# A change to a kernel

A Trainium2 kernel in Tile. Each change is traced through the code before it is run; then its result is given, and at the end why.

## The inputs

From the reference program:

~~~python
D_MODEL = 1024
BATCH = 1
SEQ = 512
DEPTH = 1
N_META = 16
GDN_HEADS = 8
GDN_DK = 128
GDN_DV = 128
CONV_WIDTH = 4
CHUNK = 64
ATT_HEADS = 8
ATT_KV_HEADS = 2
ATT_HD = 128
ATT_GROUP = ATT_HEADS // ATT_KV_HEADS
IDX_HEADS = 8
IDX_HD = 64
TOPK_MAX = 256
Q_BLOCK = 128
ROPE_THETA = 10000.0
D_FF = 4 * D_MODEL
EPS = 1e-6
GDN_QK_W = GDN_HEADS * GDN_DK
GDN_V_W = GDN_HEADS * GDN_DV
ATT_Q_W = ATT_HEADS * ATT_HD
ATT_KV_W = ATT_KV_HEADS * ATT_HD
SPLITS = (GDN_QK_W, GDN_QK_W, GDN_V_W, GDN_V_W, GDN_HEADS, GDN_HEADS,
          ATT_Q_W, ATT_KV_W, ATT_KV_W, IDX_HEADS * IDX_HD, IDX_HD, IDX_HEADS,
          D_MODEL, D_MODEL)
N_IN = sum(SPLITS)
kernel_name = "hybrid_gdn_dsa_gated_block"
_drawn_inputs = setup_inputs
def setup_inputs(seed: int = 0) -> dict:
    key = jax.random.key(seed)
    ks = jax.random.split(key, 20)
    f32 = jnp.float32
    def nrm(k, shape, scale):
        return jax.random.normal(k, shape, f32) * scale
    def gain(k, shape):
        return 1.0 + 0.02 * jax.random.normal(k, shape, f32)
    dt = jnp.exp(jax.random.uniform(ks[5], (DEPTH, GDN_HEADS), f32, math.log(1e-3), math.log(1e-1)))
    return {
        "x": jax.random.normal(ks[0], (BATCH, SEQ, D_MODEL), f32),
        "meta_tokens": nrm(ks[1], (N_META, D_MODEL), 1.0),
        "pre_mix_norm": gain(ks[2], (DEPTH, D_MODEL)),
        "w_in": nrm(ks[3], (DEPTH, D_MODEL, N_IN), D_MODEL ** -0.5),
        "conv_w": nrm(ks[4], (DEPTH, CONV_WIDTH, 2 * GDN_QK_W + GDN_V_W), CONV_WIDTH ** -0.5),
        "a_log": jnp.log(jax.random.uniform(ks[6], (DEPTH, GDN_HEADS), f32, 1.0, 16.0)),
        "dt_bias": jnp.log(jnp.expm1(dt)),
        "gdn_norm": gain(ks[7], (DEPTH, GDN_DV)),
        "w_branch_gdn": nrm(ks[8], (DEPTH, GDN_V_W, D_MODEL), GDN_V_W ** -0.5),
        "w_branch_dsa": nrm(ks[9], (DEPTH, ATT_Q_W, D_MODEL), ATT_Q_W ** -0.5),
        "w_out": nrm(ks[10], (DEPTH, D_MODEL, D_MODEL), D_MODEL ** -0.5),
        "post_mix_norm": gain(ks[11], (DEPTH, D_MODEL)),
        "pre_mlp_norm": gain(ks[12], (DEPTH, D_MODEL)),
        "w_up": nrm(ks[13], (DEPTH, D_MODEL, D_FF), D_MODEL ** -0.5),
        "w_down": nrm(ks[14], (DEPTH, D_FF, D_MODEL), D_FF ** -0.5),
        "post_mlp_norm": gain(ks[15], (DEPTH, D_MODEL)),
    }
def setup_inputs(seed=0):
    import zlib
    import numpy as np
    out = dict(_drawn_inputs(seed))
    spreads = {}
    factors = {'gdn_norm': 3.797, 'post_mix_norm': 3.79, 'pre_mlp_norm': 13.824, 'post_mlp_norm': 17.705}
    for name, (base, spread) in spreads.items():
        noise = np.random.default_rng([zlib.crc32(name.encode()), seed]).standard_normal(out[name].shape)
        drawn = base * np.exp(spread * noise) if base else spread * noise
        out[name] = __import__('jax').numpy.asarray(drawn.astype(out[name].dtype))
    for name, factor in factors.items():
        out[name] = (out[name] * factor).astype(out[name].dtype)
    return out
~~~

## The kernel

This version passes the check below. Parts that the changes do not touch are left out, as marked.

~~~python
import math
from contextlib import ExitStack
import numpy as np
import concourse.bass as bass
import concourse.tile as tile
from concourse import mybir
from concourse._compat import with_exitstack
F32 = mybir.dt.float32
F32R = mybir.dt.float32r
I32 = mybir.dt.int32
AF = mybir.ActivationFunctionType
ALU = mybir.AluOpType
AX = mybir.AxisListType
PSUM = bass.MemoryType.PSUM
DRAM = bass.MemoryType.DRAM
P = 128
D = 1024
KT = D // P
NM = 16
L = 512
T = NM + L
HT = T // 2
NH = 8
NT = L // P
DFF = 4096
EPS = 1e-6
BIG = 1e30
TOPK = 128
IDX_H = 8
IDX_D = 64
S4 = {"a": 4 * T, "b": 4 * L}
@with_exitstack
def hybrid_block(ctx: ExitStack, tc: tile.TileContext, io: dict, dbg=None):
    nc = tc.nc
    V, S, G, TE = nc.vector, nc.scalar, nc.gpsimd, nc.tensor
    def pool(name, bufs=1, stack=ctx, **kw):
        return stack.enter_context(tc.tile_pool(name=name, bufs=bufs, **kw))
    def f(ap):
        return ap.bitcast(F32)
    cst = pool("cst")
    wp = pool("wp")
    wk = pool("wk")
# ... lines 43 to 49 left out
    def ptile(name, p=None):
        return (p or pp).tile([P, 512], F32, tag="ps", name=name)
    def stile(name):
        return ptile(name, sp)
    def const(name, shape, dt=F32, tag=None):
        return cst.tile(shape, dt, tag=tag or name, name=name)
    ident = const("ident", [P, P])
    G.memset(ident, 0.0)
    G.affine_select(ident, ident, pattern=[[-1, P]], compare_op=ALU.not_equal, fill=1.0, base=0, channel_multiplier=1)
    tri1 = wk.tile([P, 2, P], F32, tag="tb", name="tri1", bufs=2)
    tri, ones = tri1[:, 0, :], tri1[:, 1, :]
    one = const("one", [P, 1])
    G.memset(one, 1.0)
    G.memset(ones, 1.0)
    G.affine_select(tri, ones, pattern=[[1, P]], compare_op=ALU.is_ge, fill=0.0, base=0, channel_multiplier=-1)
    gT = const("gT", [P, KT])
    nc.sync.dma_start(gT, io["preT"])
# ... lines 67 to 72 left out
    def wload(src, n, name):
        raw = wp.tile([P, 1024], F32, tag="raw", name=f"raw_{name}", bufs=2)
        nc.sync.dma_start(raw[:, :n], src)
        hi = wp.tile([P, 1024], F32R, tag="hl", name=f"hi_{name}", bufs=5)
        lo = wp.tile([P, 1024], F32R, tag="hl", name=f"lo_{name}", bufs=5)
        S.copy(hi[:, :n], raw[:, :n])
        V.tensor_tensor(lo[:, :n], raw[:, :n], f(hi[:, :n]), ALU.subtract)
        return hi, lo
    def rsqrt(out, a, shape, tag):
        p, n = shape
        y, t, h = (wk.tile([P, 40], F32, tag=f"rs_{x}", name=f"{x}_{tag}")[:p, :n] for x in "yth")
# ... lines 84 to 86 left out
        for it in range(3):
            if n == 1:
                V.scalar_tensor_tensor(t, y, y, h, ALU.mult, ALU.mult)
            else:
                V.tensor_tensor(t, y, y, ALU.mult)
                V.tensor_tensor(t, t, h, ALU.mult)
            V.scalar_tensor_tensor(out if it == 2 else y, t, 1.5, y, ALU.add, ALU.mult)
    def negabs(out, a):
        V.tensor_scalar(out.bitcast(I32), a.bitcast(I32), -(2**31), None, ALU.bitwise_or)
    def tokcols(t):
        return (0, NM) if t == 0 else (NM + (t - 1) * P, P)
    nhi = npool.tile([P, KT, T], F32R, name="nhi")
    nlo = npool.tile([P, KT, T], F32R, name="nlo")
    rb = const("rb", [P, T])
    sqs = wk.tile([P, T], F32, tag="ca", name="sqs", bufs=2)
    xr_ = slots.tile([P, KT, T], F32, tag="s1", name="xr")
    for k in range(KT):
# ... lines 104 to 107 left out
        sq = sqs if k == 0 else wk.tile([P, T], F32, tag="ca", name=f"xsq{k}", bufs=2)
        S.activation(sq, xr, AF.Square)
        S.activation(nhi[:, k, :], xr, AF.Copy, scale=gT[:, k : k + 1])
        V.scalar_tensor_tensor(nlo[:, k, :], xr, gT[:, k : k + 1], f(nhi[:, k, :]), ALU.mult, ALU.subtract)
        if k:
            V.tensor_tensor(sqs, sqs, sq, ALU.add)
    def token_scales():
        ssn = stile("ssn")
        rn_a = const("rn_a", [P, 5])
        rn = const("rn", [P, 5])
        V.memset(rn_a, 1.0)
        for t in range(5):
            c, n = tokcols(t)
            TE.matmul(ssn[:n, t : t + 1], sqs[:, c : c + n], one, start=True, stop=True)
        V.tensor_scalar(rn_a[:, 1:5], ssn[:, 1:5], 1.0 / D, EPS, ALU.mult, ALU.add)
        V.tensor_scalar(rn_a[:NM, 0:1], ssn[:NM, 0:1], 1.0 / D, EPS, ALU.mult, ALU.add)
        rsqrt(rn, rn_a, (P, 5), "n")
        def rows():
            pb, pc = stile("pb"), stile("pc")
            for t in range(5):
                c, n = tokcols(t)
                dg = wk.tile([P, P], F32, tag="cb", name=f"dg{t}", bufs=2)
                V.tensor_scalar(dg[:n, :n], ident[:n, :n], rn[:n, t : t + 1], None, ALU.mult)
                if t:
                    TE.matmul(pb[:, c - NM : c - NM + n], ones, dg, start=True, stop=True)
                else:
                    TE.matmul(pc[:, :n], ones[:n, :], dg[:n, :n], start=True, stop=True)
            S.copy(rb[:, :NM], pc[:, :NM])
            S.copy(rb[:, NM:], pb)
        return rn, rows
    def proj_a(w, name, moving=None, m=P, full=True):
        hi, lo = w
        mh, ml, base = moving if moving is not None else (nhi, nlo, 0 if full else NM)
        parts = [(ptile(f"pa_{name}_{i}"), c, HT) for i, c in enumerate((0, HT))] if full else [(ptile(f"pa_{name}"), 0, L)]
        for pt, c, n in parts:
            for k in range(KT):
                ws, ms = slice(k * m, (k + 1) * m), slice(base + c, base + c + n)
                TE.matmul(pt[:m, :n], hi[:, ws], mh[:, k, ms], start=(k == 0), stop=False)
                TE.matmul(pt[:m, :n], hi[:, ws], ml[:, k, ms], start=False, stop=False)
                TE.matmul(pt[:m, :n], lo[:, ws], mh[:, k, ms], start=False, stop=(k == KT - 1))
        return parts
    misc = const("misc", [96, T])
    G.memset(misc[64:96, :], 0.0)
    for pt, c, n in proj_a(w_misc, "misc", m=88):
        S.copy(misc[:88, c : c + n], pt[:88, :n])
    scp = stile("scp")
    for t in range(1, 5):
        c, n = tokcols(t)
# ... lines 156 to 164 left out
    def small(name, n=5):
        return const(name, [P, n, NH])
# ... lines 167 to 184 left out
    V.scalar_tensor_tensor(gg, gg, -1.0, ea.rearrange("p (o h) -> p o h", o=1).to_broadcast([P, 5, NH]), ALU.mult, ALU.mult)
    gcp = stile("gcp")
    g4 = gg[:, 1:5, :].rearrange("p a b -> p (a b)")
    TE.matmul(gcp[:, 8:40], tri, g4, start=True, stop=True)
    TE.matmul(gcp[:NM, 0:8], tri[:NM, :NM], gg[:NM, 0, :], start=True, stop=True)
    TE.matmul(gcp[:, 48:80], ones, g4, start=True, stop=True)
    TE.matmul(gcp[:NM, 40:48], ones[:NM, :NM], gg[:NM, 0, :], start=True, stop=True)
    gc, gl = small("gc"), small("gl")
    for dst, o in ((gc, 0), (gl, 40)):
# ... lines 194 to 196 left out
    egc, egl, kts = small("egc"), small("egl"), small("kts")
    S.activation(egc, gc, AF.Exp)
    S.activation(egl, gl, AF.Exp)
    V.tensor_tensor(kts, gl, gc, ALU.subtract)
    S.activation(kts, kts, AF.Exp)
    gtp = stile("gtp")
    TE.transpose(gtp[:32, 0:P], gc[:, 1:5, :].rearrange("p a b -> p (a b)"), ident)
    TE.transpose(gtp[:NH, P : P + NM], gc[:NM, 0, :], ident[:NM, :NM])
    gts = wk.tile([32, P + NM], F32, tag="cb", name="gts", bufs=2)
    V.tensor_copy(gts[:, 0:P], gtp[:32, 0:P])
    V.tensor_copy(gts[:NH, P : P + NM], gtp[:NH, P : P + NM])
    gcd = dr.tile([32, P], F32, name="gcd")
    gcdm = dr.tile([NH, NM], F32, name="gcdm")
    G.dma_start(gcd, gts[:, 0:P])
    G.dma_start(gcdm, gts[:NH, P : P + NM])
    egts = wk.tile([P, T], F32, tag="cb", name="egts", bufs=2)[:32, :P]
    last_exp = S.activation(egts, gts[:, 0:P], AF.Exp)
    egcd = dr.tile([32, P], F32, name="egcd")
    E = slots.tile([P, 32, P], F32, tag="s2", name="E")
    for h in range(NH):
        G.dma_start(E[:, 4 * h : 4 * h + 4, :], gcd.rearrange("(o j h) c -> h o j c", o=1, h=NH)[h].broadcast_to([P, NT, P]))
    G.dma_start(egcd, egts)
    zsp = cst.tile([P, 1024], F32, tag="st", name="zsp", bufs=2)[:NM]
    Em, Lmm = (zsp[:, o : o + P].rearrange("p (h s) -> p h s", s=NM) for o in (768, 896))
    G.dma_start(Em, gcdm.rearrange("(o a) b -> o a b", o=1).broadcast_to([NM, NH, NM]))
    ngc = small("ngc")
    V.tensor_scalar(ngc, gc, -1.0, None, ALU.mult)
    for h in range(NH):
        S.activation(Em[:, h, :], Em[:, h, :], AF.Abs, bias=ngc[:NM, 0, h : h + 1])
    def decay_abs(h):
        for i in range(4 * h, 4 * h + 4):
            S.activation(E[:, i, :], E[:, i, :], AF.Abs, bias=ngc[:, 1 + i % 4, h : h + 1])
    if dbg:
        dbg("misc", misc[:88]); dbg("gc", gc); dbg("beta", beta)
    silu = []
    def conv(g, c0, parts_of, out, name):
        cv = wk.tile([P, T], F32, tag="cv", name=f"cv_{name}", bufs=2)
        for pt, c, n in parts_of:
            S.copy(cv[:, c : c + n], pt[:, :n])
        V.tensor_tensor(cv, cv, rb, ALU.mult)
        y = wk.tile([P, T], F32, tag="y", name=f"cy_{name}", bufs=2)[:, : T - c0]
        S.activation(y, cv[:, c0:], AF.Copy, scale=convw[:, g, 3:4])
        for s in range(1, 4):
            o = max(c0, s)
            V.scalar_tensor_tensor(y[:, o - c0 :], cv[:, o - s : T - s], convw[:, g, 3 - s : 4 - s], y[:, o - c0 :], ALU.mult, ALU.add)
        with tc.issue_after(last_exp.ins):
            silu.append(S.activation(y if out is None else out, y, AF.Silu))
        return y
    kT = slots.tile([P, NH, T], F32, tag="s1", name="kT")
    ssk = const("ssk", [P, 2, 5, 4])
    G.memset(ssk[:, :, 0, :], 1.0)
    rk = const("rk", [P, 2, 5, 4])
    a1, a2, a3 = (small(x) for x in ("a1", "a2", "a3"))
    LD = 4 * (32 * P + 32)
    ld = [dr.tile([16, LD], F32, name=f"ld{x}") for x in range(2)]
    lam = slots.tile([P, 4096], F32, tag="s6", name="lam")
    lhs = slots.tile([P, 32, P], F32, tag="s3", name="lhs")
    lt = lam[:, 0:1024].rearrange("p (r s) -> p r s", s=32)
    XL = lam[:, 1024:3072].rearrange("p (i c) -> p i c", c=64)
    L1 = lam[:, 3072:4096].rearrange("p (i c) -> p i c", c=32)
    def keys(h):
        w = wload(io["w_k"][h], 1024, f"k{h}")
        sq = conv(8 + h, 0, proj_a(w, f"k{h}"), kT[:, h, :], f"k{h}")
        S.activation(sq, kT[:, h, :], AF.Square)
        ps = stile(f"kss{h}")
        for t in range(5):
            c, n = tokcols(t)
            TE.matmul(ps[:n, t : t + 1], sq[:, c : c + n], one, start=True, stop=True)
        x = h // 4
        S.copy(ssk[:, x, 1:5, h % 4], ps[:, 1:5])
        S.copy(ssk[:NM, x, 0, h % 4 : h % 4 + 1], ps[:NM, 0:1])
    def products(x):
        nonlocal last_exp
        h0 = 4 * x
        with tc.issue_after(silu[-1].ins):
            for h in range(h0, h0 + 4):
                e = E[:, 4 * h : 4 * h + 4, :]
                last_exp = S.activation(e, e, AF.Exp, scale=-1.0)
            if x == 0:
                last_exp = S.activation(Em, Em, AF.Exp, scale=-1.0)
        hh = slice(h0, h0 + 4)
        V.tensor_scalar(ssk[:, x], ssk[:, x], EPS, None, ALU.add)
        rsqrt(rk[:, x].rearrange("p a b -> p (a b)"), ssk[:, x].rearrange("p a b -> p (a b)"), (P, 20), f"k{x}")
        V.tensor_tensor(a2[:, :, hh], rk[:, x], beta[:, :, hh], ALU.mult)
        V.tensor_tensor(a1[:, :, hh], a2[:, :, hh], rk[:, x], ALU.mult)
        V.scalar_tensor_tensor(a3[:, :, hh], a1[:, :, hh], -1.0, egc[:, :, hh], ALU.mult, ALU.mult)
        for h in range(h0, h0 + 4):
            gp = stile(f"gp{h}")
            for j in range(NT):
                kt = kT[:, h, NM + j * P : NM + (j + 1) * P]
                TE.matmul(gp[:, j * P : (j + 1) * P], kt, kt, start=True, stop=True)
            for j in range(NT):
                V.scalar_tensor_tensor(lhs[:, 4 * h + j, :], gp[:, j * P : (j + 1) * P], a1[:, 1 + j, h : h + 1], E[:, 4 * h + j, :], ALU.mult, ALU.mult)
        ii = slice(16 * x, 16 * x + 16)
        G.dma_start(ld[x][:, : P * P].rearrange("i (c s) -> c i s", s=P), lhs[:, ii, :])
        for b in range(4):
            q = slice(64 * x + 16 * b, 64 * x + 16 * b + 16)
            G.dma_start(lt[q], ld[x].rearrange("i (b q) -> b i q", b=4)[b][:, : 32 * P].rearrange("i (r c) -> i r c", c=P)[:, :, 0:32])
        for q in range(2):
            r1, r2 = slice(64 * q, 64 * q + 32), slice(64 * q + 32, 64 * q + 64)
            G.tensor_copy(L1[r2, ii, :], lhs[r2, ii, r1])
        G.tensor_copy(XL[64:128, ii, :], lhs[64:128, ii, 0:64])
    for h in range(NH):
        keys(h)
        if h > 3:
            decay_abs(2 * h - 8)
            decay_abs(2 * h - 7)
        if h == 5:
            products(0)
    products(1)
    gpm = stile("gpm")
    for h in range(NH):
        TE.matmul(gpm[:NM, h * NM : (h + 1) * NM], kT[:, h, 0:NM], kT[:, h, 0:NM], start=True, stop=True)
    for h in range(NH):
        V.scalar_tensor_tensor(Lmm[:, h, :], gpm[:NM, h * NM : (h + 1) * NM], a1[:NM, 0, h : h + 1], Em[:, h, :], ALU.mult, ALU.mult)
    G.affine_select(E, E, pattern=[[0, 32], [1, P]], compare_op=ALU.is_ge, fill=0.0, base=0, channel_multiplier=-1)
    xd = dr.tile([2, 4, 16, 32, 32], F32, name="xd")
    yd = dr.tile([2, 4, 16, 32, 32], F32, name="yd")
    lm_ = dr.tile([NH, NM, NM], F32, name="lm_")
    ym_ = dr.tile([NH, NM, NM], F32, name="ym_")
    G.dma_start(lm_.rearrange("h r s -> r h s"), Lmm)
    def substitute(nlane, n, lt, x, tmp):
        G.memset(x, 0.0)
        G.memset(x.rearrange("p a b -> p (a b)")[:, 0 : n * n : n + 1], 1.0)
        for s in range(n - 1):
            a, b = n - 1 - s, s + 1
            tv = tmp[:, : a * b].rearrange("p (a b) -> p a b", b=b)
            V.tensor_tensor(tv, lt[:, s + 1 :, s : s + 1].to_broadcast([nlane, a, b]), x[:, s : s + 1, :b].to_broadcast([nlane, a, b]), ALU.mult)
            V.tensor_tensor(x[:, s + 1 :, :b], x[:, s + 1 :, :b], tv, ALU.subtract)
            yield
        V.tensor_copy(tmp.rearrange("p (a b) -> p a b", b=n), x.rearrange("p a b -> p b a"))
    Ym = const("Ym", [NM, NH, NM])
    Y = [slots.tile([P, S4[x]], F32, tag=f"s4{x}", name=f"Y{x}")[:, :2048].rearrange("p (i c) -> p i c", c=P) for x in "ab"]
    def inverse():
        lx, ltmp = (wk.tile([P, 1024], F32, tag="tb", name=f"sub{x}", bufs=2) for x in range(2))
        xl = lx.rearrange("p (a b) -> p a b", b=32)
        for x in range(2):
            G.memset(Y[x], 0.0)
        G.memset(XL[0:32, :, 32:64], 0.0)
        yield from substitute(P, 32, lt, xl, ltmp)
        for x in range(2):
            lanes = slice(64 * x, 64 * x + 64)
            G.dma_start(yd[x].rearrange("b i r s -> (b i) (r s)"), ltmp[lanes])
            G.dma_start(xd[x].rearrange("b i r s -> (b i) (r s)"), lx[lanes])
        for x in range(2):
            ii = slice(16 * x, 16 * x + 16)
            for b in range(4):
                r = slice(32 * b, 32 * b + 32)
                G.dma_start(Y[x][r, :, r], yd[x, b].rearrange("i s c -> s i c"))
                if b < 3:
                    G.dma_start((XL[r, ii, r] if b < 2 else L1[r, ii]), xd[x, b].rearrange("i r s -> r i s"))
        yield
        zl, zx = (zsp[:NH, o : o + 256].rearrange("p (a b) -> p a b", b=NM) for o in (0, 256))
        G.dma_start(zl, lm_)
        zt = zsp[:NH, 512:768]
        yield from substitute(NH, NM, zl, zx, zt)
        G.dma_start(ym_.rearrange("h s c -> h (s c)"), zt)
        G.dma_start(Ym, ym_.rearrange("h s c -> s h c"))
    inv = inverse()
    def advance(n):
        for _ in range(n):
            next(inv, None)
    vb = slots.tile([P, 32, P], F32, tag="s5", name="vb")
    vbm = cst.tile([NM, NH, P], F32, tag="st", name="vbm", bufs=2)
    for h in range(NH):
        w = wload(io["w_v"][h], 1024, f"v{h}")
        vT = conv(16 + h, 0, proj_a(w, f"v{h}"), None, f"v{h}")
        advance(3)
        ps, pm = stile(f"vtp{h}"), stile(f"vtm{h}")
        for j in range(NT):
            TE.transpose(ps[:, j * P : (j + 1) * P], vT[:, NM + j * P : NM + (j + 1) * P], ident)
        TE.transpose(pm[:NM, 0:P], vT[:, 0:NM], ident)
        for j in range(NT):
            S.mul(vb[:, 4 * h + j, :], ps[:, j * P : (j + 1) * P], a2[:, 1 + j, h : h + 1])
        S.mul(vbm[:, h, :], pm[:NM, 0:P], a2[:NM, 0, h : h + 1])
    qT = slots.tile([P, NH, L], F32, tag="s3", name="qT")
    ssq = const("ssq", [P, NT, NH])
    for h in range(NH):
        w = wload(io["w_q"][h], 1024, f"q{h}")
        q = qT[:, h, :]
        sq = conv(h, NM, proj_a(w, f"q{h}"), q, f"q{h}")
        S.activation(sq, q, AF.Square)
        ps = stile(f"qss{h}")
        for j in range(NT):
            TE.matmul(ps[:, j : j + 1], sq[:, j * P : (j + 1) * P], one, start=True, stop=True)
        S.copy(ssq[:, :, h], ps[:, 0:NT])
        pa = stile(f"qk{h}")
        for j in range(NT):
            c = j * P
            TE.matmul(pa[:, c : c + P], kT[:, h, NM + c : NM + c + P], q[:, c : c + P], start=True, stop=True)
        e = E[:, 4 * h : 4 * h + 4, :]
        V.tensor_tensor(e, pa.rearrange("p (j c) -> p j c", c=P), e, ALU.mult)
        ex = wk.tile([P, L], F32, tag="cc", name=f"qex{h}", bufs=2)
        G.dma_start(ex.rearrange("p (j c) -> p j c", c=P), egcd.rearrange("(o j h) c -> h o j c", o=1, h=NH)[h].broadcast_to([P, NT, P]))
        V.tensor_tensor(q, q, ex, ALU.mult)
        advance(4)
    rq, rqq = small("rq", NT), small("rqq", NT)
    advance(60)
    V.tensor_scalar(ssq, ssq, EPS, None, ALU.add)
    rsqrt(rq.rearrange("p a b -> p (a b)"), ssq.rearrange("p a b -> p (a b)"), (P, 32), "q")
    V.tensor_scalar(rq, rq, float(P) ** -0.5, None, ALU.mult)
    V.scalar_tensor_tensor(rqq, rq, 1.0 / P, rq, ALU.mult, ALU.mult)
    Mt = wk.tile([P, 1024], F32, tag="tb", name="Mt", bufs=2)
    for half in range(2):
        pm, py = stile(f"pm{half}"), stile(f"py{half}")
        for q in range(2):
            r1, r2 = slice(64 * q, 64 * q + 32), slice(64 * q + 32, 64 * q + 64)
            for i in range(16):
                e = half * 16 + i
                TE.matmul(pm[r1, 32 * i : 32 * i + 32], L1[r2, e, :], Y[half][r2, i, r2], start=True, stop=True)
        for q in range(2):
            r1 = slice(64 * q, 64 * q + 32)
            S.copy(Mt[r1, half * 512 : half * 512 + 512], pm[r1, :])
        for q in range(2):
            r1 = slice(64 * q, 64 * q + 32)
            for i in range(16):
                e = half * 16 + i
                TE.matmul(py[r1, 32 * i : 32 * i + 32], (L1 if q else XL)[r1, e, 0:32], Mt[r1, 32 * e : 32 * e + 32], start=True, stop=True)
        for q in range(2):
            r1, r2 = slice(64 * q, 64 * q + 32), slice(64 * q + 32, 64 * q + 64)
            S.mul(Y[half][r1, :, r2], py[r1, :].rearrange("p (a b) -> p a b", b=32), -1.0)
        V.transpose(XL[32:64, half * 16 : half * 16 + 16, 0:32], Y[half][0:32, :, 32:64])
    for qd in range(4):
        pm, py = stile(f"pm2{qd}"), stile(f"py2{qd}")
        M2 = wk.tile([64, 512], F32, tag="tb", name=f"M2{qd}", bufs=2)
        for i in range(8):
            e = qd * 8 + i
            TE.matmul(pm[:64, 64 * i : 64 * i + 64], XL[64:128, e, :], Y[e // 16][64:128, e % 16, 64:128], start=True, stop=True)
        S.copy(M2[:, :512], pm[:64, :])
        for i in range(8):
            e = qd * 8 + i
            TE.matmul(py[:64, 64 * i : 64 * i + 64], XL[0:64, e, :], M2[:, 64 * i : 64 * i + 64], start=True, stop=True)
        S.mul(Y[qd // 2][0:64, qd % 2 * 8 : qd % 2 * 8 + 8, 64:128], py[:64, :].rearrange("p (a b) -> p a b", b=64), -1.0)
    if dbg:
        pass
    def proj_b(src, name, lhs, evac, tiles=range(NT)):
        ws = [wload(src[c], 1024, f"{name}{c}") for c in range(2)]
        for t in tiles:
            pt = ptile(f"pb_{name}{t}")[:, :256]
            for k in range(KT):
                lh, ll = lhs(k, t)
                whi, wlo = (a[:, (k % 4) * 256 : (k % 4) * 256 + 256] for a in ws[k // 4])
                TE.matmul(pt, lh, whi, start=(k == 0), stop=False)
                TE.matmul(pt, lh, wlo, start=False, stop=False)
                TE.matmul(pt, ll, whi, start=False, stop=(k == KT - 1))
            evac(pt, t)
    gnh = const("gnh", [P, P])
    G.dma_start(gnh, io["gdn_norm"].broadcast_to([P, P]))
    zn = slots.tile([P, NT, D], F32, tag="s6", name="zn")
    for hf in range(4):
        def z_evac(pt, t, hf=hf):
            zg = wk.tile([P, T], F32, tag="y", name=f"zg{hf}{t}", bufs=2)[:, :256]
            S.activation(zg, pt, AF.Silu, scale=rn[:, 1 + t : 2 + t])
            V.tensor_tensor(
                zn[:, t, hf * 256 : hf * 256 + 256].rearrange("p (a b) -> p a b", b=P), zg.rearrange("p (a b) -> p a b", b=P),
                gnh.rearrange("p (o b) -> p o b", o=1).to_broadcast([P, 2, P]), ALU.mult,
            )
        proj_b(io["w_z"][hf], f"z{hf}", lambda k, t: (nhi[:, k, NM + t * P : NM + (t + 1) * P], nlo[:, k, NM + t * P : NM + (t + 1) * P]), z_evac)
    def ktok(cols, n, col, h0, name):
        ps = stile(f"ktp{name}")
        for i in range(4):
            TE.transpose(ps[:n, i * P : (i + 1) * P], kT[:, h0 + i, cols], ident)
        kt = wk.tile([P, 512], F32, tag="cc", name=f"kt{name}", bufs=2)[:n].rearrange("p (a b) -> p a b", b=P)
        V.tensor_tensor(kt, ps[:n].rearrange("p (a b) -> p a b", b=P), kts[:n, col, h0 : h0 + 4].rearrange("p (a o) -> p a o", o=1).to_broadcast([n, 4, P]), ALU.mult)
        return kt
    def hs(i):
        return slice(i * P, (i + 1) * P)
    def recurrence():
        st = cst.tile([P, NH, P], F32, tag="st", name="st_m", bufs=2)
        grp = (0, 4)
        kt = [ktok(slice(0, NM), NM, 0, h0, f"m{h0}") for h0 in grp]
        for a, h0 in enumerate(grp):
            pw, pu = stile(f"pwm{h0}"), stile(f"pum{h0}")
            for i in range(4):
                TE.matmul(pw[:NM, hs(i)], Ym[:, h0 + i, :], vbm[:, h0 + i, :], start=True, stop=True)
            wsb = wk.tile([P, 512], F32, tag="cb", name=f"wm{h0}", bufs=2)[:NM]
            S.copy(wsb, pw[:NM, :])
            for i in range(4):
                TE.matmul(pu[:, hs(i)], kt[a][:, i, :], wsb[:, hs(i)], start=True, stop=True)
            S.copy(st[:, h0 : h0 + 4, :].rearrange("p a b -> p (a b)"), pu)
        for j in range(NT):
            last = j == NT - 1
            c = slice(NM + j * P, NM + (j + 1) * P)
            st2 = None if last else cst.tile([P, NH, P], F32, tag="st", name=f"st_{j}", bufs=2)
            sso = wk.tile([P, NH], F32, tag="sso", name=f"sso{j}", bufs=2)
            osb = wk.tile([P, NH, P], F32, tag="tb", name=f"osb{j}", bufs=2)
            pk, R, pw, wsb, kt = {}, {}, {}, {}, {}
            for h0 in grp:
                pk[h0] = stile(f"pk{j}{h0}")
                for i in range(4):
                    TE.matmul(pk[h0][:, hs(i)], kT[:, h0 + i, c], st[:, h0 + i, :], start=True, stop=True)
            for h0 in grp:
                R[h0] = wk.tile([P, 512], F32, tag="ca", name=f"R{j}{h0}", bufs=2)
# ... lines 490 to 492 left out
            for h0 in grp:
                pw[h0] = stile(f"pw{j}{h0}")
                for i in range(4):
                    TE.matmul(pw[h0][:, hs(i)], Y[h0 // 4][:, 4 * i + j, :], R[h0][:, hs(i)], start=True, stop=True)
                wsb[h0] = wk.tile([P, 512], F32, tag="cb", name=f"w{j}{h0}", bufs=2)
                S.copy(wsb[h0], pw[h0])
            if not last:
                kt = [ktok(c, P, 1 + j, h0, f"{j}{h0}") for h0 in grp]
                for a, h0 in enumerate(grp):
                    pu = stile(f"pu{j}{h0}")
                    for i in range(4):
                        TE.matmul(pu[:, hs(i)], kt[a][:, i, :], wsb[h0][:, hs(i)], start=True, stop=True)
                    for i in range(4):
                        h = h0 + i
                        V.scalar_tensor_tensor(st2[:, h, :], st[:, h, :], egl[:, 1 + j, h : h + 1], pu[:, hs(i)], ALU.mult, ALU.add)
            for h0 in grp:
                po = stile(f"po{j}{h0}")
                for i in range(4):
                    h = h0 + i
                    mm = TE.matmul(po[:, hs(i)], qT[:, h, j * P : (j + 1) * P], st[:, h, :], start=True, stop=False)
                    if i:
                        tc.keep_in_program_order(mm)
                    TE.matmul(po[:, hs(i)], E[:, 4 * h + j, :], wsb[h0][:, hs(i)], start=False, stop=True)
                S.copy(osb[:, h0 : h0 + 4, :].rearrange("p a b -> p (a b)"), po)
                sq = R[h0]
                S.activation(sq, po, AF.Square)
                V.tensor_reduce(sso[:, h0 : h0 + 4], sq.rearrange("p (a b) -> p a b", b=P), AX.X, ALU.add)
            st = st2
            V.tensor_tensor(sso, sso, rqq[:, j, :], ALU.mult)
            V.tensor_scalar(sso, sso, EPS, None, ALU.add)
            ro = wk.tile([P, NH], F32, tag="ro", name=f"ro{j}", bufs=2)
# ... lines 524 to 532 left out
    def split(hi, lo, src):
        S.copy(hi, src)
        V.tensor_tensor(lo, src, f(hi), ALU.subtract)
    yhi = slots.tile([P, NH, L], F32R, tag="s1", name="yhi")
    ylo = slots.tile([P, NH, L], F32R, tag="s2", name="ylo")
    for h in range(NH):
        ps = stile(f"yt{h}")
        for j in range(NT):
            TE.transpose(ps[:, j * P : (j + 1) * P], zn[:, j, h * P : (h + 1) * P], ident)
        split(yhi[:, h, :], ylo[:, h, :], ps)
    def rope_tables(name):
        tb = wk.tile([P, 2, T], F32, tag="tb", name=f"tb_{name}", bufs=2)
        nc.sync.dma_start(tb, io[name])
        for i in range(2):
            V.tensor_tensor(tb[:, i, :], tb[:, i, :], rb, ALU.mult)
        return tb
    def rope(parts, tb, half, base, out, name, np_=P):
        for pt, c, n in parts:
            u = wk.tile([P, T], F32, tag="y", name=f"ru_{name}{c}", bufs=2)
            b = base + c
            for s in range(0, np_, half):
                d = s ^ half
                S.copy(u[d : d + half, :n], pt[s : s + half, :n])
            V.tensor_tensor(u[:np_, :n], u[:np_, :n], tb[:np_, 1, b : b + n], ALU.mult)
            o = out[:np_, c : c + n]
            V.tensor_tensor(o, pt[:np_, :n], tb[:np_, 0, b : b + n], ALU.mult)
            V.tensor_tensor(o, o, u[:np_, :n], ALU.add)
    tbi = rope_tables("rope_i")
    ik = cst.tile([P, 2, T], F32R, tag="st", name="ik", bufs=2)
    ikr = wk.tile([P, T], F32, tag="cv", name="ikr", bufs=2)
# ... lines 563 to 567 left out
    iq = slots.tile([P, 2, 4, L], F32R, tag="s3", name="iq")
    for m in range(4):
        w = wload(io["w_iq"][m], 1024, f"iq{m}")
        r = wk.tile([P, T], F32, tag="cv", name=f"iqr{m}", bufs=2)[:, :L]
        rope(proj_a(w, f"iq{m}", full=False), tbi, 32, NM, r, f"iq{m}")
        split(iq[:, 0, m, :], iq[:, 1, m, :], r)
    wi = small("wi", NT)
# ... lines 575 to 577 left out
    ak = slots.tile([P, S4["a"]], F32R, tag="s4a", name="ak").rearrange("p (x g t) -> p x g t", x=2, g=2)
    mask = slots.tile([P, S4["b"]], F32, tag="s4b", name="mask")[:, : sum(nks)]
    for i in range(NT):
        nk = nks[i]
        parts = [(0, nk)] if nk <= 512 else [(0, nk // 2), (nk // 2, nk // 2)]
        acc = mask[:, offs[i] : offs[i] + nk]
        for h in range(IDX_H):
# ... lines 585 to 587 left out
            r = wk.tile([P, T], F32, tag="ca", name=f"ir{i}{h}", bufs=2)[:, :nk]
            for o, n in parts:
                ps = stile(f"is{i}{h}{o}")
                TE.matmul(ps[:, :n], iq[rows, 0, m, qs], ik[rows, 0, o : o + n], start=True, stop=False)
                TE.matmul(ps[:, :n], iq[rows, 0, m, qs], ik[rows, 1, o : o + n], start=False, stop=False)
                TE.matmul(ps[:, :n], iq[rows, 1, m, qs], ik[rows, 0, o : o + n], start=False, stop=True)
                S.activation(r[:, o : o + n], ps[:, :n], AF.Relu)
            if h == 0:
                V.tensor_scalar(acc, r, wi[:, i, 0:1], None, ALU.mult)
            else:
                V.scalar_tensor_tensor(acc, r, wi[:, i, h : h + 1], acc, ALU.mult, ALU.add)
        if dbg:
            dbg(f"acc{i}", acc)
        tail = acc[:, nk - P : nk]
        G.affine_select(tail, tail, pattern=[[-1, P]], compare_op=ALU.is_ge, fill=-BIG, base=0, channel_multiplier=1)
    def gate(wname, m, out):
        w = wload(io[wname][m], 1024, f"{wname}{m}")
        ((pt, _, _),) = proj_a(w, f"{wname}{m}", full=False)
        V.tensor_tensor(out, pt, rb[:, NM:], ALU.mult)
        S.activation(out, out, AF.Tanh, scale=0.5)
    mg = slots.tile([P, KT, L], F32, tag="s5", name="mg")
    for m in range(KT):
        sg = wk.tile([P, T], F32, tag="cv", name=f"sga{m}", bufs=2)[:, :L]
        gate("w_ga", m, sg)
        w = wload(io["w_bg"][m], 1024, f"bg{m}")
        ((pt, _, _),) = proj_a(w, f"bg{m}", moving=(yhi, ylo, 0), full=False)
        V.scalar_tensor_tensor(mg[:, m, :], sg, 1.0, pt, ALU.add, ALU.mult)
    if dbg:
        dbg("mg", mg)
    tba = rope_tables("rope_a")
    av = [cst.tile([P, 5, 256], F32R, tag="st", name=f"av{x}", bufs=2) for x in range(2)]
    for g in range(2):
        w = wload(io["w_ak"][g], 1024, f"ak{g}")
        r = wk.tile([P, T], F32, tag="cv", name=f"akr{g}", bufs=2)
        rope(proj_a(w, f"ak{g}"), tba, 64, 0, r, f"ak{g}")
        split(ak[:, 0, g, :], ak[:, 1, g, :], r)
    for g in range(2):
        w = wload(io["w_av"][g], 1024, f"av{g}")
        vT = wk.tile([P, T], F32, tag="cv", name=f"avT{g}", bufs=2)
        for pt, c, n in proj_a(w, f"av{g}"):
            V.tensor_tensor(vT[:, c : c + n], pt[:, :n], rb[:, c : c + n], ALU.mult)
        ps, pm = stile(f"avp{g}"), stile(f"avm{g}")
        for t in range(4):
            TE.transpose(ps[:, t * P : (t + 1) * P], vT[:, t * P : (t + 1) * P], ident)
# ... lines 632 to 636 left out
    def queries(g):
        a = slots.tile([P, 2, 4, L], F32R, tag=("s6", "s3")[g], name=f"aq{g}")
        aq.append(a)
        for r_ in range(4):
            w = wload(io["w_aq"][4 * g + r_], 1024, f"aq{g}{r_}")
            r = wk.tile([P, T], F32, tag="cv", name=f"aqr{g}{r_}", bufs=2)[:, :L]
            rope(proj_a(w, f"aq{g}{r_}", full=False), tba, 64, NM, r, f"aq{g}{r_}")
            split(a[:, 0, r_, :], a[:, 1, r_, :], r)
    queries(0)
    for i in range(NT):
        nk = nks[i]
        mk = mask[:, offs[i] : offs[i] + nk]
        m8 = wk.tile([P, 8], F32, tag="m8", name=f"m8{i}", bufs=2)
        if i == 0:
            rev = wk.tile([P, 512], F32, tag="cc", name="rev", bufs=2)[:, :nk]
# ... lines 652 to 656 left out
            head = rev[:, 0:P]
            G.affine_select(head, head, pattern=[[1, P]], compare_op=ALU.is_ge, fill=-BIG, base=1 - P, channel_multiplier=1)
            V.tensor_copy(mk, rev[:, ::-1])
        else:
            for _ in range(TOPK // 8):
                V.max(m8, mk)
# ... lines 663 to 666 left out
    lms = slots.tile([P, 2, 4, T], F32, tag="s1", name="lms")
    scale = float(P) ** -0.5
    def softmax(g, i):
        nk = nks[i]
        parts = [(0, nk)] if nk <= 512 else [(0, nk // 2), (nk // 2, nk // 2)]
        qs = slice(i * P, (i + 1) * P)
        a = aq[g]
        lm = lms[:, i % 2, :, :nk]
        mx = wk.tile([P, 3, 4], F32, tag="mx", name=f"mx{i}{g}", bufs=2)
        for r_ in range(4):
            init = -3.0e38
            for pi, (o, n) in enumerate(parts):
                ps = stile(f"as{i}{g}{r_}{o}")
                TE.matmul(ps[:, :n], a[:, 0, r_, qs], ak[:, 0, g, o : o + n], start=True, stop=False)
                TE.matmul(ps[:, :n], a[:, 0, r_, qs], ak[:, 1, g, o : o + n], start=False, stop=False)
                TE.matmul(ps[:, :n], a[:, 1, r_, qs], ak[:, 0, g, o : o + n], start=False, stop=True)
                m_ = mx[:, pi, r_ : r_ + 1]
                V.tensor_tensor_reduce(
# ... lines 685 to 688 left out
        nm, sm, rs = (wk.tile([P, 4], F32, tag=x, name=f"{x}{i}{g}", bufs=2) for x in ("nm", "sm", "rs"))
# ... lines 690 to 696 left out
    def values(g, i, lm):
        a, nk = aq[g], nks[i]
        qs = slice(i * P, (i + 1) * P)
        po = stile(f"ao{i}{g}")
        ntile = -(-nk // P)
        for t in range(ntile):
            n = min(P, nk - t * P)
            ps = stile(f"apt{i}{g}{t}")
            for r_ in range(4):
                TE.transpose(ps[:n, r_ * P : (r_ + 1) * P], lm[:, r_, t * P : t * P + n], ident)
            ph = wk.tile([P, 512], F32R, tag="ca", name=f"ph{i}{g}{t}", bufs=2)
            pl = wk.tile([P, 512], F32R, tag="cb", name=f"pl{i}{g}{t}", bufs=2)
            split(ph[:n], pl[:n], ps[:n])
            vh, vl = (av[x][:n, t, g * P : (g + 1) * P] for x in range(2))
            TE.matmul(po, vh, ph[:n], start=(t == 0), stop=False)
            TE.matmul(po, vh, pl[:n], start=False, stop=False)
            TE.matmul(po, vl, ph[:n], start=False, stop=(t == ntile - 1))
        split(a[:, 0, :, qs], a[:, 1, :, qs], po.rearrange("p (a b) -> p a b", b=P))
    pend = None
# ... lines 716 to 724 left out
    sgb = slots.tile([P, KT, L], F32, tag="s2", name="sgb")
# ... lines 726 to 733 left out
    mhi = slots.tile([P, KT, L], F32R, tag="s1", name="mhi")
    mlo_ = [slots.tile([P, S4[x]], F32R, tag=f"s4{x}", name=f"mlo{x}")[:, :2048].rearrange("p (k t) -> p k t", t=L) for x in "ab"]
    mlo = [mlo_[k // 4][:, k % 4, :] for k in range(KT)]
    for m in range(KT):
# ... lines 738 to 740 left out
        for k in range(KT):
            oh, ol = (aq[k // 4][:, x, k % 4, :] for x in range(2))
            ws = slice(k * P, (k + 1) * P)
            TE.matmul(pt, hi[:, ws], oh, start=(k == 0), stop=False)
            TE.matmul(pt, hi[:, ws], ol, start=False, stop=False)
            TE.matmul(pt, lo[:, ws], oh, start=False, stop=(k == KT - 1))
        tm = wk.tile([P, T], F32, tag="y", name=f"tm{m}", bufs=2)[:, :L]
        V.scalar_tensor_tensor(tm, sgb[:, m, :], 1.0, pt, ALU.add, ALU.mult)
        V.tensor_tensor(tm, tm, mg[:, m, :], ALU.add)
        split(mhi[:, m, :], mlo[m], tm)
    h2 = slots.tile([P, NT, D], F32, tag="s3", name="h2")
    n2h = mp.tile([P, KT, L], F32R, name="n2h")
    n2l = mp.tile([P, KT, L], F32R, name="n2l")
    gx = slots.tile([P, 4, D], F32, tag="s5", name="gx")
# ... lines 755 to 757 left out
    xs = slots.tile([P, NT, D], F32, tag="s6", name="xs")
    nc.sync.dma_start(xs, io["x"].rearrange("(t p) d -> p t d", p=P))
    ss2 = const("ss2", [P, NT, 4])
    def rms(out, a, t, sc_, name):
        v = wk.tile([P, 1], F32, tag="rv", name=f"rv_{name}", bufs=2)
        if a.shape[-1] > 1:
            V.reduce_sum(v, a, axis=AX.X)
            a = v
        V.tensor_scalar(v, a, sc_, EPS, ALU.mult, ALU.add)
        rsqrt(out, v, (P, 1), name)
    def mix_done(t):
        r1 = wk.tile([P, 1], F32, tag="r1", name=f"r1{t}", bufs=2)
# ... lines 770 to 774 left out
        s1 = wk.tile([P, 1], F32, tag="s1", name=f"s1{t}", bufs=2)
        S.activation(n2, h, AF.Square, accum_out=s1)
        r2 = wk.tile([P, 1], F32, tag="r2", name=f"r2{t}", bufs=2)
        rms(r2, s1, t, 1.0 / D, f"n2{t}")
        V.scalar_tensor_tensor(n2, h, r2, gmlp, ALU.mult, ALU.mult)
        for b in range(2):
            ps = stile(f"n2t{t}{b}")
            for k in range(4):
                TE.transpose(ps[:, k * P : (k + 1) * P], n2[:, (4 * b + k) * P : (4 * b + k + 1) * P], ident)
            ts = slice(t * P, (t + 1) * P)
            split(n2h[:, 4 * b : 4 * b + 4, ts], n2l[:, 4 * b : 4 * b + 4, ts], ps.rearrange("p (a b) -> p a b", b=P))
    for n in range(8):
        half, hf = n // 4, n % 4
        def o_evac(pt, t, hf=hf):
            cs = slice(hf * 256, hf * 256 + 256)
            V.tensor_tensor(h2[:, t, cs], pt, gpost[:, cs], ALU.mult)
            jk = wk.tile([P, T], F32, tag="ca", name=f"jk{hf}{t}", bufs=2)[:, :256]
            S.activation(jk, pt, AF.Square, accum_out=ss2[:, t, hf : hf + 1])
            if hf == 3:
                mix_done(t)
# ... lines 795 to 800 left out
    gfin = wk.tile([P, D], F32, tag="tb", name="gfin", bufs=2)
    G.dma_start(gfin, io["post_mlp_norm"].broadcast_to([P, D]))
    acc_ = [slots.tile([P, S4[x]], F32, tag=f"s4{x}", name=f"macc{x}")[:, :2048].rearrange("p (t d) -> p t d", d=D) for x in "ab"]
    acc = [acc_[t // 2][:, t % 2, :] for t in range(NT)]
    ss3 = const("ss3", [P, NT, 4])
    NG = DFF // 1024
    us = {}
    def up_tile(g, i, c0, n):
        uh, ul = us[g]
        nm = f"up{g}{i}{c0}"
        hi, lo = wload(io["w_up"][8 * g + i], 1024, nm)
        pt = ptile(nm)[:, :n]
        ms = slice(c0, c0 + n)
        for k in range(KT):
            ws = slice(k * P, (k + 1) * P)
            TE.matmul(pt, hi[:, ws], n2h[:, k, ms], start=(k == 0), stop=False)
            TE.matmul(pt, hi[:, ws], n2l[:, k, ms], start=False, stop=False)
            TE.matmul(pt, lo[:, ws], n2h[:, k, ms], start=False, stop=(k == KT - 1))
        r = wk.tile([P, T], F32, tag="cv", name=f"r{nm}", bufs=2)[:, :n]
        S.activation(r, pt, AF.Relu)
        u = wk.tile([P, T], F32, tag="y", name=f"u{nm}", bufs=2)[:, :n]
        V.tensor_tensor(u, r, r, ALU.mult)
        split(uh[:, i, ms], ul[:, i, ms], u)
    def up(g):
        uh = slots.tile([P, 8, L], F32R, tag=("s2", "s6")[g % 2], name=f"uh{g}")
        ul = slots.tile([P, 8, L], F32R, tag=("s1", "s5")[g % 2], name=f"ul{g}")
        us[g] = (uh, ul)
        first = 4 if g == 0 else 0
        for c0 in (0, 256):
            for i in range(first):
                up_tile(g, i, c0, 256)
        for i in range(first, 8):
            up_tile(g, i, 0, L)
    def down(g):
        uh, ul = us[g]
        last = g == NG - 1
        def d_evac(pt, t, hf):
            cs = slice(hf * 256, hf * 256 + 256)
            a = acc[t][:, cs]
            if g == 0:
                S.copy(a, pt)
            else:
                V.tensor_tensor(a, a, pt, ALU.add)
            if not last:
                return
            jk = wk.tile([P, T], F32, tag="ca", name=f"jd{hf}{t}", bufs=2)[:, :256]
            S.activation(jk, a, AF.Square, accum_out=ss3[:, t, hf : hf + 1])
            V.tensor_tensor(a, a, gfin[:, cs], ALU.mult)
            if hf == 3:
                r3 = wk.tile([P, 1], F32, tag="r1", name=f"r3{t}", bufs=2)
                rms(r3, ss3[:, t, :], t, 1.0 / D, f"fin{t}")
                for x in (slice(0, 512), slice(512, 1024)):
                    o = acc[t][:, x]
                    V.scalar_tensor_tensor(o, o, r3, h2[:, t, x], ALU.mult, ALU.add)
                    nc.sync.dma_start(io["out"][t * P : (t + 1) * P, x], o)
        for tiles in ((0, 1), (2, 3)) if last else (range(NT),):
            for hf in range(4):
                proj_b(
# ... lines 859 to 869 left out
def layout(x, meta_tokens, pre_mix_norm, w_in, conv_w, a_log, dt_bias, gdn_norm, w_branch_gdn, w_branch_dsa, w_out,
           post_mix_norm, pre_mlp_norm, w_up, w_down, post_mlp_norm):
    def cols(w, c0, n, width=P):
        k = w.shape[0] // P
        a = np.asarray(w)[:, c0 : c0 + n * width].reshape(k, P, n, width)
        return a.transpose(2, 1, 0, 3).reshape(n, P, k * width)
    w = np.asarray(w_in)[0]
# ... lines 877 to 886 left out
    def rows(w):
        a = np.asarray(w).reshape(-1, 2, 4, P, 4, 256)
        return a.transpose(0, 4, 1, 3, 2, 5).reshape(-1, 4, 2, P, 1024)
    def table(dim):
        e = (-(np.arange(0, dim, 2, dtype=np.float32)) / np.float32(dim)).astype(np.float64)
        inv = (10000.0**e).astype(np.float32)
        ang = np.arange(T, dtype=np.float32)[None, :] * inv[:, None]
        c, s = np.cos(ang), np.sin(ang)
        r = P // dim
        return np.stack([np.tile(np.concatenate([c, c]), (r, 1)), np.tile(np.concatenate([-s, s]), (r, 1))], axis=1).astype(np.float32)
# ... lines 897 to 906 left out
OUT = "out"
def kernel(**inputs):
    import concourse.bacc as bacc
    from concourse.bass_utils import run_bass_kernel_spmd
    arrays = layout(**inputs)
    nc = bacc.Bacc("TRN2", target_bir_lowering=False, num_devices=1)
    io = {k: nc.dram_tensor(k, a.shape, mybir.dt.from_np(a.dtype), kind="ExternalInput").ap() for k, a in arrays.items()}
    io[OUT] = nc.dram_tensor(OUT, (L, D), F32, kind="ExternalOutput").ap()
    with tile.TileContext(nc) as tc:
        hybrid_block(tc, io)
    r = run_bass_kernel_spmd(nc, [arrays], core_ids=[0])
    return r.results[0][OUT].reshape(1, L, D)
~~~

## The check

Each version is built for the chip and then run in the instruction-level simulator with its race detector on. The run must end, and the outputs must be finite and agree with the reference within bounds. A version can fail by a data race, a semaphore race, a deadlock, NaN or inf, wrong values, a read of memory that it has not written, or a refusal by the build. The simulator fills memory that was never written with NaN and refuses most reads of bytes that still belong to an earlier tile. Tile gives a tile its slot at its first write; tiles of one tag take their slots in the order in which the code first writes them, while other ready work may be reordered; a deadlock over slots is found when the kernel is built.

## Change 1, to the kernel above

~~~diff
--- before.py
+++ after.py
@@ -229,12 +229,16 @@
     if dbg:
         dbg("misc", misc[:88]); dbg("gc", gc); dbg("beta", beta)
     silu = []
-    def conv(g, c0, parts_of, out, name):
-        cv = wk.tile([P, T], F32, tag="cv", name=f"cv_{name}", bufs=2)
+    def conv(g, c0, parts_of, out, name, wide=False):
+        if wide:
+            both = wk.tile([P, 2, T], F32, tag="tb", name=f"cb_{name}", bufs=2)
+            cv, y = both[:, 0, :], both[:, 1, : T - c0]
+        else:
+            cv = wk.tile([P, T], F32, tag="cv", name=f"cv_{name}", bufs=2)
+            y = wk.tile([P, T], F32, tag="y", name=f"cy_{name}", bufs=2)[:, : T - c0]
         for pt, c, n in parts_of:
             S.copy(cv[:, c : c + n], pt[:, :n])
         V.tensor_tensor(cv, cv, rb, ALU.mult)
-        y = wk.tile([P, T], F32, tag="y", name=f"cy_{name}", bufs=2)[:, : T - c0]
         S.activation(y, cv[:, c0:], AF.Copy, scale=convw[:, g, 3:4])
         for s in range(1, 4):
             o = max(c0, s)
@@ -256,7 +260,7 @@
     L1 = lam[:, 3072:4096].rearrange("p (i c) -> p i c", c=32)
     def keys(h):
         w = wload(io["w_k"][h], 1024, f"k{h}")
-        sq = conv(8 + h, 0, proj_a(w, f"k{h}"), kT[:, h, :], f"k{h}")
+        sq = conv(8 + h, 0, proj_a(w, f"k{h}"), kT[:, h, :], f"k{h}", wide=h % 4 > 1)
         S.activation(sq, kT[:, h, :], AF.Square)
         ps = stile(f"kss{h}")
         for t in range(5):
@@ -301,20 +305,11 @@
         if h > 3:
             decay_abs(2 * h - 8)
             decay_abs(2 * h - 7)
-        if h == 5:
-            products(0)
-    products(1)
-    gpm = stile("gpm")
-    for h in range(NH):
-        TE.matmul(gpm[:NM, h * NM : (h + 1) * NM], kT[:, h, 0:NM], kT[:, h, 0:NM], start=True, stop=True)
-    for h in range(NH):
-        V.scalar_tensor_tensor(Lmm[:, h, :], gpm[:NM, h * NM : (h + 1) * NM], a1[:NM, 0, h : h + 1], Em[:, h, :], ALU.mult, ALU.mult)
-    G.affine_select(E, E, pattern=[[0, 32], [1, P]], compare_op=ALU.is_ge, fill=0.0, base=0, channel_multiplier=-1)
+    products(0)
     xd = dr.tile([2, 4, 16, 32, 32], F32, name="xd")
     yd = dr.tile([2, 4, 16, 32, 32], F32, name="yd")
     lm_ = dr.tile([NH, NM, NM], F32, name="lm_")
     ym_ = dr.tile([NH, NM, NM], F32, name="ym_")
-    G.dma_start(lm_.rearrange("h r s -> r h s"), Lmm)
     def substitute(nlane, n, lt, x, tmp):
         G.memset(x, 0.0)
         G.memset(x.rearrange("p a b -> p (a b)")[:, 0 : n * n : n + 1], 1.0)
@@ -361,6 +356,15 @@
     for h in range(NH):
         w = wload(io["w_v"][h], 1024, f"v{h}")
         vT = conv(16 + h, 0, proj_a(w, f"v{h}"), None, f"v{h}")
+        if h == 0:
+            products(1)
+            gpm = stile("gpm")
+            for h in range(NH):
+                TE.matmul(gpm[:NM, h * NM : (h + 1) * NM], kT[:, h, 0:NM], kT[:, h, 0:NM], start=True, stop=True)
+            for h in range(NH):
+                V.scalar_tensor_tensor(Lmm[:, h, :], gpm[:NM, h * NM : (h + 1) * NM], a1[:NM, 0, h : h + 1], Em[:, h, :], ALU.mult, ALU.mult)
+            G.dma_start(lm_.rearrange("h r s -> r h s"), Lmm)
+            G.affine_select(E, E, pattern=[[0, 32], [1, P]], compare_op=ALU.is_ge, fill=0.0, base=0, channel_multiplier=-1)
         advance(3)
         ps, pm = stile(f"vtp{h}"), stile(f"vtm{h}")
         for j in range(NT):
~~~

### Trace

1. The diff, hunk by hunk.
- Hunk 1, `conv`: new flag `wide`. When set, `cv` and `y` are the two halves of one `wk` tile `both`, shape [P, 2, T], tag "tb", bufs=2. Otherwise they keep tags "cv" and "y", and the `tile()` call for `y` moves up.
- Hunk 2, `keys`: `wide=h % 4 > 1`, true for h = 2, 3, 6, 7.
- Hunk 3: `products(0)` moves from h == 5 to after the key loop. Removed here: `products(1)`, the `gpm` matmuls, the `Lmm` writes, the `affine_select` on `E`, the DMA into `lm_`.
- Hunk 4: those blocks reappear in the value loop under `if h == 0:`, after `conv` for v0 and before `advance(3)`. Two inner loops are written `for h in range(NH)`. Touched: `lhs` (s3), `lam` (s6), `E` (s2), `zsp` (st), PSUM tag "ps", and the name `h`.

2. Space of tag "tb". `both` takes 2 × 528 × 4 = 4224 bytes per partition. `rope_tables` already allocates [P, 2, T] F32 under "tb", so the slot size is unchanged and `wk` does not grow.

3. Can the wide tiles deadlock over the two "tb" slots? Order of first writes: `tri1`, `cb_k2`, `cb_k3`, `cb_k6`, `cb_k7`, `sub0`, `sub1`.
- `tri1` is last read by the `gcp` matmuls and by `rows()` through `ones`. The call of `rows()` is in lines left out. `rows()` writes `rb`, which every `conv` reads, so it precedes key 0.
- `cb_k2` takes the free slot. `cb_k3` needs the release of `tri1`, which depends on nothing from the keys.
- `cb_k6` needs `cb_k2` released; its last readers are the `kss2` matmuls on `sq`. `cb_k7` likewise follows `kss3`.
- `sub0` and `sub1` follow `kss6` and `kss7`.
Every release depends on earlier code, so the slots form no cycle.

4. Contents of the wide tile. With `c0` = 0, `cv` is filled by `S.copy(cv[:, c : c + n], ...)` for (0, 264) and (264, 264), all 528 columns. `y` is written whole by `S.activation(y, cv[:, c0:], AF.Copy, ...)` before the three taps read it. The halves are disjoint and both start at partition 0. `S.activation(sq, kT[:, h, :], AF.Square)` then overwrites `y`. For the narrow path, the slot comes at the first write, so moving the `tile()` call alters nothing.

5. `products(0)` after the loop. It reads `ssk[:, 0]` (keys 0 to 3) and `E` rows 0 to 15. `decay_abs` runs for heads 0,1 at h=4, heads 2,3 at h=5, heads 4,5 at h=6, heads 6,7 at h=7. All are traced before it. `issue_after(silu[-1].ins)` names the Silu of k7, an earlier instruction. The convs k6 and k7 now follow the older `last_exp` (on `egts`). Both edges point backward in the code.

6. `products(1)` under `h == 0`. Its `E` exps follow the Silu of v0, and that Silu follows the last exp of `products(0)`; the chain is forward only. Its own `for h in range(h0, h0 + 4)` is local to the function `products` and does not reach the caller. Does any reader of its outputs come earlier in the code?
- `lt[64:128]`, `L1`, `XL` are read in `inverse()`, a generator whose body first runs at `advance(3)`, after the moved block.
- `a1[:NM, 0, h]` for h = 4..7 is written in `products(1)`, ahead of the `Lmm` loop.
- `a2` is read by `S.mul(vb...)`, later still.
- `G.affine_select(E, E, ...)` comes after the `lhs` products that read unmasked `E`, and before the query loop.
- `lm_` is written before `G.dma_start(zl, lm_)`, which runs after 31 yields of the first `substitute`.
Each read has its writer traced ahead of it.

7. PSUM. The projection tiles of v0 come from `ptile` and are drained by the copies in `conv`. `gp4`..`gp7` and `gpm` come from `stile`; each is written by matmuls with `start=True, stop=True` on disjoint columns and read straight after. The pool sizes are in lines 43 to 49, left out. No earlier `stile` tile waits on later code at this point.

8. The name `h`. The two inner loops stand directly in the body of `hybrid_block`, inside `for h in range(NH):`. Python rebinds the same variable, so after `for h in range(NH): V.scalar_tensor_tensor(Lmm[:, h, :], ...)` it holds 7. The rest of the first trip runs with h = 7 while `vT` holds head 0:
- `ps, pm = stile("vtp7"), stile("vtm7")`, filled with transposes of head 0's values.
- `S.mul(vb[:, 4 * h + j, :], ...)` writes rows 28, 29, 30, 31, scaled by `a2[:, 1 + j, 7:8]`.
- `S.mul(vbm[:, h, :], ...)` writes `vbm[:, 7, :]`.
The outer iterator is unaffected: trip 1 has h = 1 and writes rows 4..7 and `vbm[:, 1, :]`; trip 4 writes rows 16..19; trip 7 writes rows 28..31 and `vbm[:, 7, :]` again, correctly. Rows 0..3 of `vb` and `vbm[:, 0, :]` have no writer in any trip. The names `vtp7` and `vtm7` occur twice; the Trainium skill does not say whether the builder refuses a repeated tile name, and the verdict does not rest on it.

9. Who reads the unwritten bytes? In `recurrence`: `TE.matmul(pw[:NM, hs(i)], Ym[:, h0 + i, :], vbm[:, h0 + i, :], ...)` with h0 = 0, i = 0 reads `vbm[:, 0, :]`, 16 partitions × 128 floats. The read of `vb` would sit in lines 490 to 492, which are left out. The `vbm` read alone suffices.

10. What those bytes hold. `vbm` has tag "st" in `cst`, bufs=2. The printed tiles of that tag in order: `zsp`, `vbm`, `st_m`, and later ones. `zsp` is live through `inverse()` (it holds `Em`, `Lmm`, `zl`, `zx`, `zt`), so `vbm` takes the second slot. No printed line puts an earlier tile there, and `vb` is likewise the first printed tile of tag "s5". The bytes are therefore never written and hold the simulator's NaN fill, not another tile's data. The matmul carries NaN into `pw[:16, 0:128]`, then `wsb`, `pu`, `st[:, 0, :]`, head 0's `po`, `zn`, `yhi`, and through the branch projection into every output column. An earlier tile of tag "st" or "s5" in lines left out would turn this into a refused read of stale bytes.

11. Weighing. Steps 2 to 7 close: space, slots, ordering edges and moved reads hold. The fault of steps 8 to 10 is certain on every schedule, since it is fixed when Python traces the loop. It is first met at the `vbm[:, 0, :]` matmul in `recurrence`. The slot is fresh by the printed lines, so NaN is the expected report; a report of an unwritten read ranks second, a refusal over repeated names third. The forecast is failure by NaN.

Verdict before the run: it produces NaN or inf (chance of passing: 2 in 100).

### Result

The version read memory that it had not written, or went out of bounds.

~~~text
RuntimeError: Attempt to read data for sbuf tensor vbm_1060 (id: 107) accessed memory that's uninitialized
~~~

## Trying a fix

Step 8 already found the fault and step 9 its reader. The message's uninitialized `vbm_1060` is the tile `vbm`, whose head 0 part gets no writer because the two inner loops of the moved block rebind `h` to 7. A repair must keep the outer `h`; renaming both inner variables does.

~~~diff
--- before.py
+++ after.py
@@ -360,8 +360,8 @@
             products(1)
             gpm = stile("gpm")
-            for h in range(NH):
-                TE.matmul(gpm[:NM, h * NM : (h + 1) * NM], kT[:, h, 0:NM], kT[:, h, 0:NM], start=True, stop=True)
-            for h in range(NH):
-                V.scalar_tensor_tensor(Lmm[:, h, :], gpm[:NM, h * NM : (h + 1) * NM], a1[:NM, 0, h : h + 1], Em[:, h, :], ALU.mult, ALU.mult)
+            for hm in range(NH):
+                TE.matmul(gpm[:NM, hm * NM : (hm + 1) * NM], kT[:, hm, 0:NM], kT[:, hm, 0:NM], start=True, stop=True)
+            for hm in range(NH):
+                V.scalar_tensor_tensor(Lmm[:, hm, :], gpm[:NM, hm * NM : (hm + 1) * NM], a1[:NM, 0, hm : hm + 1], Em[:, hm, :], ALU.mult, ALU.mult)
             G.dma_start(lm_.rearrange("h r s -> r h s"), Lmm)
             G.affine_select(E, E, pattern=[[0, 32], [1, P]], compare_op=ALU.is_ge, fill=0.0, base=0, channel_multiplier=-1)
~~~

With `hm` in both inner loops, the first trip keeps h = 0, so `vb` rows 0 to 3 and `vbm[:, 0, :]` are written and the names `vtp7` and `vtm7` occur once. The patch adds no tile and no edge. What remains is a second fault that the first one hid, in the moved `products(1)`, the wide tiles or the ordering edges; steps 2 to 7 found none, so a pass is likely. Chance of passing: 88 in 100.

The patched version passed the check.

The run confirms that `hm` in both inner loops is enough. The patched version, not run on a chip, passes with the wide tiles and both moved blocks in place, though no run tested those hunks alone. The patch cures the fault, adds no ordering and gives up no part of the change. Renaming the variable of the value loop throughout its body would serve as well.

## Why change 1 failed

The rule that decides comes from the code: an inner Python loop rebinds a name of the enclosing function. In the passing kernel these loops stood between the key loop and the value loop, where the leftover 7 was rebound before use. The code settles that a chip would be harmed too (not run): head 0's values never reach its own rows of `vb` and `vbm`, and stale SBUF bytes would enter its state.

The trace in hindsight. The forecast of failure held, with the right cause and tensor, but it named the wrong report. Steps 8 and 9 decided it, and their numbers recount correctly.

Step 10 is false in "The matmul carries NaN into `pw[:16, 0:128]`": the simulator refused the read of `vbm` as uninitialized. Step 11 is false in "NaN is the expected report": the unwritten read, ranked second, was met first.

Step 6 is false in saying that `L1` and `XL` are read in `inverse()`: that generator reads `lt` and only writes other parts of `L1` and `XL`, which the matmuls after the query loop read; the step's conclusion still holds. Step 10's fresh slot rested on left-out lines; steps 3 and 7 also leaned on left-out lines. The failing run shows that the repeated names `vtp7` and `vtm7` were accepted and that the build found no deadlock over slots. The pass of the patched version bears out the conclusions of steps 2 to 7 taken together.

To carry over. When a block with its own `for` loop is moved into the body of another loop, check whether both use the same variable, and list which slices the rest of that trip then writes. Where part of a partly written tile has no writer, the run can stop at the first read of it, as it did for `vbm`, before any NaN spreads; a forecast of NaN needs proof that the read itself is let through.
